# Select phase: the low half of each streamed tile formed by a negated copy and an accumulating DMA on the GpSimd queue, with the heads unrolled on GpSimd and VectorE

A Trainium2 kernel in raw Bass, reviewed for correctness before it was run.

## The reference

~~~python
import math
import jax, jax.numpy as jnp
from jax import lax
import numpy as np
D_MODEL = 1024
BATCH = 1
SEQ = 1024
DEPTH = 1
MEM_LEN = 256
C_CONV = D_MODEL
CONV_WIDTH = 31
SB_HEADS = 16
SB_HEAD_DIM = D_MODEL // SB_HEADS
D_ATT = SB_HEADS * SB_HEAD_DIM
N_BRANCHES = 2
D_IN = 2 * C_CONV + 3 * D_ATT + N_BRANCHES * D_MODEL
Q_BLOCK = 128
XA_HEADS = 4
XA_HEAD_DIM = D_MODEL // XA_HEADS
PEER_HEADS = 8
PEER_KEYS = 128
PEER_EXPERTS = PEER_KEYS * PEER_KEYS
PEER_QDIM = 256
PEER_HALF = PEER_QDIM // 2
PEER_TOPK = 16
TOK_BLOCK = 128
EPS = 1e-6
kernel_name = "hybrid_conv_stickbreak_peer_block"
def rms_norm(x, g):
    xf = x.astype(jnp.float32)
    xf = xf * lax.rsqrt(jnp.mean(xf * xf, axis=-1, keepdims=True) + EPS)
    return (xf * g.astype(jnp.float32)).astype(x.dtype)
def layer_norm(x, g, b):
    xf = x.astype(jnp.float32)
    mu = jnp.mean(xf, axis=-1, keepdims=True)
    var = jnp.mean(jnp.square(xf - mu), axis=-1, keepdims=True)
    y = (xf - mu) * lax.rsqrt(var + EPS)
    return (y * g.astype(jnp.float32) + b.astype(jnp.float32)).astype(x.dtype)
def conformer_conv(glu_in, dw_w, dw_b, ln_g, ln_b, w_proj):
    a, gt = jnp.split(glu_in, 2, axis=-1)
    u = a * jax.nn.sigmoid(gt)
    y = lax.conv_general_dilated(
        u, dw_w[:, None, :], window_strides=(1,),
        padding=[(CONV_WIDTH - 1, 0)],
        dimension_numbers=('NWC', 'WIO', 'NWC'),
        feature_group_count=C_CONV) + dw_b
    y = jax.nn.silu(layer_norm(y, ln_g, ln_b))
    return y @ w_proj
def stick_breaking_attention(q, k, v):
    b, s, h, dh = q.shape
    n_blk = s // Q_BLOCK
    kt = k.transpose(0, 2, 1, 3)
    vt = v.transpose(0, 2, 1, 3)
    qb = q.reshape(b, n_blk, Q_BLOCK, h, dh).transpose(1, 0, 3, 2, 4)
    starts = jnp.arange(n_blk, dtype=jnp.int32) * Q_BLOCK
    key_pos = jnp.arange(s, dtype=jnp.int32)
    scale = 1.0 / math.sqrt(dh)
    def block(args):
        q_blk, t0 = args
        z = jnp.einsum('bhqd,bhkd->bhqk', q_blk, kt).astype(jnp.float32) * scale
        q_pos = t0 + jnp.arange(Q_BLOCK, dtype=jnp.int32)
        causal = key_pos[None, :] < q_pos[:, None]
        log_1m = jnp.where(causal, -jax.nn.softplus(z), 0.0)
        after = lax.cumsum(log_1m, axis=3, reverse=True) - log_1m
        w = jnp.where(causal, jnp.exp(jax.nn.log_sigmoid(z) + after), 0.0)
        return jnp.einsum('bhqk,bhkd->bhqd', w.astype(vt.dtype), vt)
    o = lax.map(block, (qb, starts))
    return o.transpose(1, 0, 3, 2, 4).reshape(b, s, h * dh)
def memory_cross_attention(h, m, w_xq, w_xkv, w_xo):
    b, s, _ = h.shape
    m_len = m.shape[1]
    q = (h @ w_xq).reshape(b, s, XA_HEADS, XA_HEAD_DIM)
    kv = (m @ w_xkv).reshape(b, m_len, 2, XA_HEADS, XA_HEAD_DIM)
    k, v = kv[:, :, 0], kv[:, :, 1]
    sc = jnp.einsum('bshd,bmhd->bhsm', q, k).astype(jnp.float32) / math.sqrt(XA_HEAD_DIM)
    p = jax.nn.softmax(sc, axis=-1).astype(v.dtype)
    o = jnp.einsum('bhsm,bmhd->bshd', p, v).reshape(b, s, D_MODEL)
    return o @ w_xo
def peer_ffn(h, w_pq, sub_keys, u_emb, v_emb):
    b, s, d = h.shape
    q = (h @ w_pq).reshape(b, s, PEER_HEADS, 2, PEER_HALF)
    sc = jnp.einsum('bshpc,pnc->bshpn', q, sub_keys).astype(jnp.float32)
    top_v, top_i = lax.top_k(sc, PEER_TOPK)
    cand = (top_v[..., 0, :, None] + top_v[..., 1, None, :]).reshape(
        b, s, PEER_HEADS, PEER_TOPK * PEER_TOPK)
    best_v, best_i = lax.top_k(cand, PEER_TOPK)
    i1 = jnp.take_along_axis(top_i[..., 0, :], best_i // PEER_TOPK, axis=-1)
    i2 = jnp.take_along_axis(top_i[..., 1, :], best_i % PEER_TOPK, axis=-1)
    expert = i1 * PEER_KEYS + i2
    gate = jax.nn.softmax(best_v, axis=-1)
    n_blk = s // TOK_BLOCK
    def to_blocks(a):
        return a.reshape(b, n_blk, TOK_BLOCK, *a.shape[2:]).swapaxes(0, 1)
    def block(args):
        h_blk, e_blk, g_blk = args
        u = u_emb[e_blk]
        a = jnp.einsum('bthkd,btd->bthk', u, h_blk).astype(jnp.float32)
        act = (jax.nn.gelu(a) * g_blk).astype(h_blk.dtype)
        return jnp.einsum('bthk,bthkd->btd', act, v_emb[e_blk])
    out = lax.map(block, (to_blocks(h), to_blocks(expert), to_blocks(gate)))
    return out.swapaxes(0, 1).reshape(b, s, d)
def setup_inputs(seed: int = 0) -> dict:
    key = jax.random.key(seed)
    ks = jax.random.split(key, 26)
    def nrm(k, shape, scale):
        return jax.random.normal(k, shape, jnp.float32) * scale
    def gain(k, shape):
        return 1.0 + 0.01 * jax.random.normal(k, shape, jnp.float32)
    L = DEPTH
    return {
        "x": nrm(ks[0], (BATCH, SEQ, D_MODEL), 1.0),
        "mem": nrm(ks[1], (BATCH, MEM_LEN, D_MODEL), 1.0),
        "norm_mix_g": gain(ks[2], (L, D_MODEL)),
        "w_in": nrm(ks[3], (L, D_MODEL, D_IN), D_MODEL ** -0.5),
        "b_gate": nrm(ks[4], (L, N_BRANCHES * D_MODEL), 0.1),
        "conv_dw_w": nrm(ks[5], (L, CONV_WIDTH, C_CONV), CONV_WIDTH ** -0.5),
        "conv_dw_b": nrm(ks[6], (L, C_CONV), 0.02),
        "conv_ln_g": gain(ks[7], (L, C_CONV)),
        "conv_ln_b": nrm(ks[8], (L, C_CONV), 0.02),
        "w_conv_out": nrm(ks[9], (L, C_CONV, D_MODEL), C_CONV ** -0.5),
        "w_attn_out": nrm(ks[10], (L, D_ATT, D_MODEL), D_ATT ** -0.5),
        "w_out": nrm(ks[11], (L, D_MODEL, D_MODEL), D_MODEL ** -0.5),
        "norm_xattn_g": gain(ks[12], (L, D_MODEL)),
        "norm_mem_g": gain(ks[13], (L, D_MODEL)),
        "w_xq": nrm(ks[14], (L, D_MODEL, D_MODEL), D_MODEL ** -0.5),
        "w_xkv": nrm(ks[15], (L, D_MODEL, 2 * D_MODEL), D_MODEL ** -0.5),
        "w_xo": nrm(ks[16], (L, D_MODEL, D_MODEL), D_MODEL ** -0.5),
        "norm_ffn_g": gain(ks[17], (L, D_MODEL)),
        "w_peer_q": nrm(ks[18], (L, D_MODEL, PEER_HEADS * PEER_QDIM), D_MODEL ** -0.5),
        "peer_sub_keys": nrm(ks[19], (L, 2, PEER_KEYS, PEER_HALF), PEER_HALF ** -0.5),
        "peer_u": nrm(ks[20], (L, PEER_EXPERTS, D_MODEL), D_MODEL ** -0.5),
        "peer_v": nrm(ks[21], (L, PEER_EXPERTS, D_MODEL), PEER_HEADS ** -0.5),
        "norm_final_g": gain(ks[22], (D_MODEL,)),
    }
def reference(x, mem, norm_mix_g, w_in, b_gate, conv_dw_w, conv_dw_b, conv_ln_g, conv_ln_b,
              w_conv_out, w_attn_out, w_out, norm_xattn_g, norm_mem_g, w_xq, w_xkv, w_xo,
              norm_ffn_g, w_peer_q, peer_sub_keys, peer_u, peer_v, norm_final_g):
    b, s, _ = x.shape
    splits = [2 * C_CONV, 2 * C_CONV + D_ATT, 2 * C_CONV + 2 * D_ATT, 2 * C_CONV + 3 * D_ATT]
    for l in range(DEPTH):
        h = rms_norm(x, norm_mix_g[l])
        proj = h @ w_in[l]
        conv_in, q, k, v, gate_logits = jnp.split(proj, splits, axis=-1)
        gates = jax.nn.sigmoid(gate_logits + b_gate[l])
        g_conv, g_attn = jnp.split(gates, 2, axis=-1)
        conv_out = conformer_conv(conv_in, conv_dw_w[l], conv_dw_b[l],
                                  conv_ln_g[l], conv_ln_b[l], w_conv_out[l])
        attn = stick_breaking_attention(q.reshape(b, s, SB_HEADS, SB_HEAD_DIM),
                                        k.reshape(b, s, SB_HEADS, SB_HEAD_DIM),
                                        v.reshape(b, s, SB_HEADS, SB_HEAD_DIM))
        attn_out = attn @ w_attn_out[l]
        x = x + (g_conv * conv_out + g_attn * attn_out) @ w_out[l]
        h = rms_norm(x, norm_xattn_g[l])
        m = rms_norm(mem, norm_mem_g[l])
        x = x + memory_cross_attention(h, m, w_xq[l], w_xkv[l], w_xo[l])
        h = rms_norm(x, norm_ffn_g[l])
        x = x + peer_ffn(h, w_peer_q[l], peer_sub_keys[l], peer_u[l], peer_v[l])
    return rms_norm(x, norm_final_g)
_drawn_inputs = setup_inputs
def setup_inputs(seed=0):
    import zlib
    import numpy as np
    out = dict(_drawn_inputs(seed))
    spreads = {}
    factors = {'norm_mix_g': 4.025,
     'conv_ln_g': 5.307,
     'conv_ln_b': 3.843,
     'norm_xattn_g': 8.0,
     'norm_mem_g': 8.0,
     'norm_ffn_g': 26.352,
     'norm_final_g': 31.792}
    for name, (base, spread) in spreads.items():
        noise = np.random.default_rng([zlib.crc32(name.encode()), seed]).standard_normal(out[name].shape)
        drawn = base * np.exp(spread * noise) if base else spread * noise
        out[name] = __import__('jax').numpy.asarray(drawn.astype(out[name].dtype))
    for name, factor in factors.items():
        out[name] = (out[name] * factor).astype(out[name].dtype)
    return out
~~~

## The kernel before

This version passed the check below.

Parts that the change does not touch are left out, as marked.

~~~python
from contextlib import ExitStack
import numpy as np
import concourse.bass as bass
from concourse import mybir
P = 128
D = 1024
T = 1024
M = 256
NC = D // P
NT = T // P
H = 512
TAPS = 31
PAD = TAPS - 1
PAIRS_PER_HEAD = 6
QUERY_AT = 3
TAIL_PAIRS = 5
SELECT_TILES = 92
SB_HD = 64
XH = 4
PH = 8
KEYS = 128
TOPK = 16
EPS = 1e-6
LOWEST = -3.4028235e38
GATE_SCALE = 32768.0
GT = 3
HALF = (384, 256)
TD = sum(HALF)
DENSE = (slice(0, HALF[0]), slice(HALF[0], TD))
ND = NT - GT
SECTIONS = ((0, 0, 1, 16), (16, 1, 2, 8), (32, 3, 4, 4), (48, 7, 9, 2))
CANDIDATES = 66
TILE_AT = (0, 128, 256, 512, 640, 384, 768, 896)
SLOTS = 8
# ... lines 35 to 38 left out
ALU = mybir.AluOpType
ACT = mybir.ActivationFunctionType
AX = mybir.AxisListType
ds = bass.ds
class Phase:
# ... lines 44 to 47 left out
    def sb(self, name, shape, dt=F32):
        return self.tensors.enter_context(self.nc.sbuf_tensor(f"{self.tag}_{name}", shape, dt))
    def at(self, name, shape, dt, offset):
        return self.nc.alloc_sbuf_tensor_at(f"{self.tag}_{name}", shape, dt, offset=offset)
    def ps(self, name, shape):
        return self.tensors.enter_context(self.nc.psum_tensor(f"{self.tag}_{name}", shape, F32))
    def sem(self, name, start=0):
        self.sems.append(self.nc.alloc_semaphore(name=f"{self.tag}_{name}"))
# ... lines 56 to 142 left out
def mixer_phase(nc, carry, front, wide, weights, y_total, gates, xT, gain, wstream, w_next, conv_w, y_out, attn_out, gate_out, gate_consts):
    with Phase(nc, "mix") as m:
        NW = 7
        CHUNKS = NC * NW
        GROUPS = [(c, h) for c in (0, 1, 2, 3, 4, 5, "turn", 6) for h in range(2)]
        NG = len(GROUPS)
        NB = NG // 2
# ... lines 150 to 219 left out
        NCELL = len(cells)
        col0 = [max(0, kb - 4 * qh) * P for qh, kb in cells]
        masked = [kb >= 4 * qh for qh, kb in cells]
        NMASK = sum(masked)
# ... lines 224 to 235 left out
        PLACES = 2 * (NCELL - 1)
# ... lines 237 to 243 left out
        TAPS_AT = [(0, 2)] + [(1, 2)] * 9 + [(1, 1), (0, 0)]
        LAST_TAPS_AT = [(0, 1)] + [(1, 1)] * 7 + [(0, 0)] * 4
        EARLY = TAPS - sum(map(sum, LAST_TAPS_AT))
# ... lines 247 to 258 left out
        ATTN_HIGH_AT = {i: i - 1 for i in range(1, NC)}
        ATTN_LOW_AT = {i: i - 2 for i in range(2, NC + 1)}
        NEXT_AT = (1, 9)
        BEGIN_AT = {i: i - 3 for i in range(3, NC + 2)}
        QK_SCALE = (float(SB_HD) ** -0.5, 1.0)
# ... lines 264 to 709 left out
class Memory:
    SIZE = 29 * 1024
# ... lines 712 to 718 left out
def merge_phase(nc, carry, front, wide, weights, y_total, gates, memory, xT, y_in, gate_in, wstream, half_out, x_out,
                memT, mem_gain, x_gain, w_next):
    with Phase(nc, "merge") as m:
# ... lines 722 to 945 left out
        def _(dve):
# ... lines 947 to 1000 left out
            def convolution(n, i, s):
# ... lines 1002 to 1005 left out
                nc.vector.tensor_tensor(flat(alo[:, ds(n - NC, 1)]), part[:, s], flat(ahi[:, ds(n - NC, 1)]).bitcast(F32),
                                        ALU.subtract).then_inc(mlo_made, 1)
            pairs(dve, convolution, NC // 2, NC)
            dve.wait_ge(x_loaded, 16)
            def sum_square(i):
                hs = slice(i % 2 * H, i % 2 * H + H)
                dve.wait_ge(x_squared, i + 1)
                if i >= 4:
                    dve.wait_ge(x_summed, i - 3)
                nc.vector.tensor_tensor(x_total[:, hs], x_total[:, hs], x_square[:, i % 2, 0:H], ALU.add).then_inc(x_summed, 1)
            for k in range(NC):
                n = 2 * NC + k
# ... lines 1018 to 1020 left out
                for h in range(2):
                    x = xy[:, k, h * H:h * H + H]
                    dve.wait_ge(group_done, n * 2 + (h + 1))
                    nc.vector.tensor_tensor(x, x, banks[:, 2 * (n % 2) + h], ALU.add).then_inc(bank_read, 1)
                    if 2 * k + h >= 3:
                        sum_square(2 * k + h - 1)
# ... lines 1027 to 1039 left out
def cross_attention_phase(nc, carry, front, wide, weights, memory, pairs, x_in, wstream, x_out, pairs_in, keysT, ffn_gain):
    with Phase(nc, "xattn") as m:
        HC = NC // XH
        MT = M // P
        S = NT // 2
        STEPS = XH * S
# ... lines 1046 to 1053 left out
        SLOTS = [(w.raw[:, 0], w.hi[:, 0], w.lo[:, 0], w.loaded[0]), (w.raw[:, 1], w.hi[:, 1], w.lo[:, 1], w.loaded[1]),
# ... lines 1055 to 1087 left out
        KV = 2 * NC
# ... lines 1089 to 1092 left out
        def keys_high(act, n):
            raw, high, _, loaded = SLOTS[slot_of(n)]
            act.wait_ge(loaded, n // 3 * 16 + 16)
            nc.scalar.activation(high[:], raw[:], ACT.Copy).then_inc(w.hi_made, 1)
        def keys_low(eng, of, n):
            raw, high, low, _ = SLOTS[slot_of(n)]
            eng.wait_ge(w.hi_made, n + 1)
            of.tensor_tensor(low[:], raw[:], high[:].bitcast(F32), ALU.subtract).then_inc(w.lo_made, 1)
        @block.sync
        def _(sync):
            sync.dma_start(x_in[:, NC - 1], xq[:, NC - 1]).then_inc(last_stored, 16)
            for n in range(4, KV + 2):
                raw, _, _, loaded = SLOTS[slot_of(n)]
                sync.wait_ge(w.lo_made, n - 2)
                sync.dma_start(raw[:], wstream[n]).then_inc(loaded, 16)
            def weights(i0, i1):
# ... lines 1109 to 1115 left out
            for i in range(2):
                sync.dma_start(pairs.raw[:, 2 * i:2 * i + 2].rearrange("p b n -> p (b n)"),
                               pairs_in[i].rearrange("p a c n -> p (a c n)")).then_inc(pair_loaded[i], 16)
            sync.dma_start(pairs.keys[:], keysT).then_inc(consts_loaded, 16)
            sync.dma_start(pairs.gain[:], ffn_gain).then_inc(consts_loaded, 16)
# ... lines 1121 to 1127 left out
        def _(pool):
            nc.gpsimd.memset(pairs.ones[:], 1.0).then_inc(ones_made, 1)
            nc.gpsimd.affine_select(out=ident[:], in_=ones[:], pattern=[[-1, P]], compare_op=ALU.is_equal, fill=0.0,
                                    base=0, channel_multiplier=1).then_inc(made, 1)
            pool.wait_ge(w.lo_made, KV)
            with pool.Fori(NC, 3 * NC // 2 + 1) as i:
                for s in range(2):
# ... lines 1135 to 1147 left out
        def _(pe):
# ... lines 1149 to 1187 left out
            pe.wait_ge(v_made, NC)
            def turn(u):
                pe.wait_ge(prob_made, 2 * u + 2)
                if u >= 2:
# ... lines 1192 to 1230 left out
        def _(act):
# ... lines 1232 to 1234 left out
            def values(k):
                act.wait_ge(v_turned, k + 1)
                nc.scalar.activation(v[:, :, k * P:k * P + P], turned[:, k % 2, :, 0:P], ACT.Copy).then_inc(v_made, 1)
            H_HIGH_AT = 5
            for n in range(KV):
# ... lines 1240 to 1257 left out
            with act.Fori(NC, 3 * NC // 2) as i:
                for s in range(2):
                    n = i * 2 + s
                    for h in range(2):
                        act.wait_ge(group_done, n * 2 + (h + 1 - KV))
                        nc.scalar.activation(xq[:, ds(n - KV, 1), h * H:h * H + H].rearrange("p a t -> p (a t)"), gemm[:, h],
                                             ACT.Copy, scale=1.0 / 16).then_inc(bank_read, 1)
                    w.split_high(act, n + 2, i - 2, s)
            def copy_turned(u):
# ... lines 1267 to 1269 left out
                s = u % S
                nc.scalar.activation(pT[:, :, 2 * s * P:2 * s * P + 2 * P], turned[:, u % 2], ACT.Copy).then_inc(pT_made, 1)
            def outputs_high(hd):
                for g in range(2 * HC):
# ... lines 1274 to 1309 left out
        def _(dve):
# ... lines 1311 to 1315 left out
            def h_low(k):
                dve.wait_ge(hhi_made, k + 1)
                nc.vector.tensor_tensor(hlo[:, k], xq[:, k], hhi[:, k].bitcast(F32), ALU.subtract).then_inc(hlo_made, 1)
            dve.wait_ge(sum_done, 1)
            norm.start(nc, dve, [(slice(h * H, h * H + H), out[:, h]) for h in range(2)], lambda h: sum_read[h])
# ... lines 1321 to 1364 left out
            def sum_square(i):
                hs = slice(i % 2 * H, i % 2 * H + H)
                dve.wait_ge(x_squared, i + 1)
                if i >= 4:
                    dve.wait_ge(x_summed, i - 3)
                nc.vector.tensor_tensor(x_total[:, hs], x_total[:, hs], sq[:, i % 2, 0:H], ALU.add).then_inc(x_summed, 1)
            for k in range(NC):
                for h in range(2):
                    x = xq[:, k, h * H:h * H + H]
                    dve.wait_ge(group_done, (3 * NC + k) * 2 + (h + 1 - KV))
                    nc.vector.tensor_tensor(x, x, gemm[:, h], ALU.add).then_inc(bank_read, 1)
                    if 2 * k + h >= 3:
                        sum_square(2 * k + h - 1)
            sum_square(2 * NC - 1)
class PairBuffers:
    SIZE = 43 * 1024
    def __init__(self, m, at):
        KB = 1024
# ... lines 1383 to 1388 left out
class Picks:
    def __init__(self, m, at, front_at):
        KB = 1024
# ... lines 1392 to 1395 left out
        self.rows = [m.at(f"rows{t}", [P, PH * TOPK], U32, at + (5632, 7680, 34304)[t]) for t in range(GT)]
        kept_at = front_at + 16 * TD
        self.coef = m.at("coef", [P, GT, PH * TOPK], F32, kept_at)
        self.row = m.at("row", [P, GT, PH * TOPK], U32, kept_at + GT * PH * TOPK * 4)
        self.small_at = at + 101888
class TileProducts:
    def __init__(self, m, nc, pairs, h_hi, h_lo, out, pairs_in):
        self.nc, self.out, self.pairs_in = nc, out, pairs_in
        self.h_hi, self.h_lo = h_hi, h_lo
        m.sb("tiles", [P, 12 * 1024])
        assert (nc.sbuf_base + 31) // 32 * 32 == pairs.at + 48 * 1024
        m.sb("pairs", [P, pairs.SIZE // 4])
        self.raw_low, self.raw, self.hi = pairs.raw_low, pairs.raw, pairs.hi
        self.ps = m.ps("products", [P, 4, H])
        self.loaded = [m.sem(f"tile_loaded{s}", start=16) for s in range(4)]
        self.hi_made, self.lo_made = m.sem("tile_hi_made", start=4), m.sem("tile_lo_made", start=4)
        self.done = m.sem("product_done")
        self.read = m.sem("product_read")
        self.freed = [m.sem(f"out_freed{c}", start=1) for c in range(2)]
    def dense(self, c):
        return self.out[:, c, 0:TD]
    def load(self, sync, x):
        sync.wait_ge(self.done, 2 * x - 6)
        sync.dma_start(self.raw[:, x % 4], self.pairs_in[x // 2, :, x % 2].rearrange("p c n -> p (c n)")
                       ).then_inc(self.loaded[x % 4], 16)
    def high(self, act, x, turn, s):
        act.wait_ge(self.loaded[s], turn * 16 + 16)
        act.wait_ge(self.done, x * 2 - 6)
        self.nc.scalar.activation(self.hi[:, s], self.raw[:, s], ACT.Copy).then_inc(self.hi_made, 1)
    def low(self, dve, x, s):
        dve.wait_ge(self.hi_made, x + 1)
        self.nc.vector.tensor_tensor(self.raw_low[:, s], self.raw[:, s], self.hi[:, s].bitcast(F32), ALU.subtract
                                     ).then_inc(self.lo_made, 1)
    def term(self, s, h, k, width):
        kp = slice(k * P, k * P + P)
        b = k // 4 * 2 + h
        return (self.hi[:, s, kp], self.raw_low[:, s, kp], self.h_hi[:, b, k % 4, 0:width], self.h_lo[:, b, k % 4, 0:width])
    def first_pair(self, pe, made):
        for k in range(NC):
            pe.wait_ge(made, k + 1)
            for c in range(4):
                mm = three_pass(self.nc, self.ps[:, c], [self.term(c // 2, c % 2, k, H)], first=(k == 0), last=(k == NC - 1))
                if k == NC - 1:
                    mm.then_inc(self.done, 1)
    def product(self, pe, x, s, h, width):
        if h == 0:
            pe.wait_ge(self.lo_made, x + 1)
        pe.wait_ge(self.read, x * 2 + (h - 3))
        bank = 2 * (s % 2) + h
        mm = three_pass(self.nc, self.ps[:, bank, 0:width], [self.term(s, h, k, width) for k in range(NC)])
        mm.then_inc(self.done, 1)
    def take(self, act, n, x, c, h, kind):
        act.wait_ge(self.done, x * 2 + (h + 1))
        if h == 0:
            act.wait_ge(self.freed[c], n * 16 + 1)
        if kind is None:
            self.nc.scalar.activation(self.out[:, c, DENSE[h]], self.ps[:, 2 * c + h, 0:HALF[h]], ACT.Gelu_apprx_tanh
                                      ).then_inc(self.read, 1)
        else:
            self.nc.scalar.activation(self.out[:, c, h * H:h * H + H], self.ps[:, 2 * c + h], ACT.Copy).then_inc(self.read, 1)
def pair_kinds():
    kinds = [0]
# ... lines 1458 to 1461 left out
def select_phase(nc, h_hi, h_lo, front, pairs, tiles, picks, tail_stored, x_out, pairs_in, a_out, x2t, u_stream, u_rows):
    with Phase(nc, "select") as m:
        K = TOPK
        KINDS = pair_kinds()
        N = len(KINDS)
# ... lines 1467 to 1529 left out
        PICKS = GT * K
        def heads(eng, body):
            body(0, True, False)
            with eng.Fori(1, PH - 1) as hd:
                body(hd, False, False)
            body(PH - 1, False, True)
        def pair_of(hd, i):
            return hd * PAIRS_PER_HEAD + (1 + i)
        def tile_of(hd, j):
            return hd * (2 * PAIRS_PER_HEAD) + (2 + j), hd * (PAIRS_PER_HEAD // 2) + (2 + j) // 4, (2 + j) % 4
        def kind_of(i, last):
            return 0 if i == QUERY_AT and not last else None
        @block.sync
        def _(sync):
            sync.dma_start(x_out[:, NC - 1], xT[:, NC - 1]).then_inc(x_stored, 16)
            u = 0
            for n, kind in enumerate(KINDS):
                for c in range(2):
# ... lines 1548 to 1555 left out
                    if kind is None:
                        sync.wait_ge(pr.read, 2 * x + 2)
                        sync.dma_start(a_out[u], pr.dense(c)).then_inc(pr.freed[c] if n < N - 1 else tail_stored, 16)
                        u += 1
            sync.wait_ge(dotted, SLOTS + PH * PICKS)
            sync.dma_start(tiles.raw[1][:], u_stream[1]).then_inc(ahead_loaded[1], 16)
            for c in range(2):
                sync.wait_ge(pr.freed[c], 16 * (N - 1) + 1)
            for i in range(2):
                sync.wait_ge(ahead_loaded[i], 16)
        @block.gpsimd
        def _(pool):
            nc.gpsimd.iota(iota16[:], pattern=[[1, K]], base=0, channel_multiplier=0,
                           allow_small_or_imprecise_dtypes=True).then_inc(made, 1)
            nc.gpsimd.iota(fifteen[:].rearrange("p t k -> p (t k)"), pattern=[[0, NT * K]], base=K - 1, channel_multiplier=0).then_inc(made, 1)
            pool.wait_ge(x2t_stored, 16)
            def fetch(hd, k):
                t, j, s = k % GT, k // GT, k % SLOTS
                if k == 0:
                    pool.wait_ge(rows_made, hd * (2 * GT) + 2 * GT)
                pool.wait_ge(dotted, hd * PICKS + (k + 1))
                pool.sem_inc(slot_held, 1)
                nc.gpsimd.indirect_dma_start(picks.slots[s][:], None, u_rows,
                                             bass.IndirectOffsetOnAxis(row_now[:, t, j:j + 1], 0)).then_inc(row_loaded[s], 16)
            def body(hd, first, last):
                if not first:
                    for k in range(PICKS):
                        fetch(hd - 1, k)
            heads(pool, body)
            for k in range(PICKS):
                fetch(PH - 1, k)
            pool.wait_ge(tile_high, 1)
            nc.gpsimd.tensor_tensor(tiles.lo[0][:], tiles.raw[0][:], tiles.hi[0][:].bitcast(F32), ALU.subtract
                                    ).then_inc(tile_low, 1)
        @block.tensor
        def _(pe):
            for h in range(2):
                nc.tensor.matmul(pr.ps[:, h], ones[:], x_total[:, h * H:h * H + H], start=True, stop=True).then_inc(sum_done, 1)
            def cross(g, turned_sem, copied):
                if g >= 2:
                    pe.wait_ge(copied, g - 1)
                for k in range(NC):
                    mm = nc.tensor.transpose(across[:, g % 2, k * P:k * P + P], xT[:, k, TILE_AT[ND + g]:TILE_AT[ND + g] + P], ident[:])
                mm.then_inc(turned_sem, 1)
            for g in range(GT):
                cross(g, x_turned, x_copied)
# ... lines 1602 to 1607 left out
            def scores(n, hd):
# ... lines 1609 to 1612 left out
                for c in range(2):
                    pe.wait_ge(pr.read, n * 4 + (2 * c + 2))
                    for t in range(NT):
                        mm = nc.tensor.matmul(scps[:, c, t], out[:, c, TILE_AT[t]:TILE_AT[t] + P], keys[:, c], start=True, stop=True)
                    mm.then_inc(pr.freed[c], 16)
            def turn(g):
                r, b = g // 2, g % 2
                if g >= 4:
                    pe.wait_ge(high_read, g - 3)
                for x in range(HALF[b] // P):
                    mm = nc.tensor.transpose(turned[:, g % 4, x * P:x * P + P],
                                             res[:, r, HALF[0] // P * b + x].rearrange("p h k -> p (h k)"), ident[:])
                mm.then_inc(turn_done, 1)
            def body(hd, first, last):
                for j in range(2 * PAIRS_PER_HEAD):
                    x, _, s = tile_of(hd, j)
                    i = j // 2
                    for h in range(2):
                        pr.product(pe, x, s, h, HALF[h] if kind_of(i, last) is None else H)
                        if h == 0 and j == 0 and first:
                            scores(0, 0)
                        if h == 0 and j == 2 * QUERY_AT + 2 and not last:
                            scores(pair_of(hd, QUERY_AT), hd + 1)
            heads(pe, body)
            for j in range(2 * TAIL_PAIRS):
                x = 2 * (N - TAIL_PAIRS) + j
                for h in range(2):
                    pr.product(pe, x, x % 4, h, HALF[h])
                if j == 2:
                    pe.wait_ge(sc_made, 2 * PH)
                    pe.wait_ge(hit_summed, PH + 1)
                    for g in range(4):
                        turn(g)
                if j == 4:
                    pe.wait_ge(gate_made, PH + 1)
                    for g in range(4, 6):
                        turn(g)
        @block.scalar
        def _(act):
            nc.scalar.preload_act_table_set("natural_log_exp_and_others")
            for h in range(2):
                norms[h].root(nc, act)
            for g in range(GT):
# ... lines 1656 to 1672 left out
            def copy_scores(hd):
                for c in range(2):
                    act.wait_ge(pr.freed[c], hd * (16 * PAIRS_PER_HEAD) + ((16 * (QUERY_AT + 1 - PAIRS_PER_HEAD)) + 17)
                                if not (isinstance(hd, int) and hd == 0) else 17)
                    act.wait_ge(index16, hd * 16 + 1)
                    nc.scalar.activation(sc[:, c], scps[:, c], ACT.Copy).then_inc(sc_made, 1)
            def exponent(hd):
                act.wait_ge(shift_made, hd + 1)
                nc.scalar.activation(expv[:], shifted[:], ACT.Exp).then_inc(exp_made, 1)
            def body(hd, first, last):
                for j in range(2 * PAIRS_PER_HEAD):
                    i = j // 2
# ... lines 1685 to 1693 left out
            def turned_high(g):
                r, b = g // 2, g % 2
                act.wait_ge(turn_done, g + 1)
                nc.scalar.activation(parts[:, r, DENSE[b]], turned[:, g % 4, 0:HALF[b]].unsqueeze(2).to_broadcast([P, HALF[b], 2]), ACT.Copy,
                                     scale=(1.0, 1.0, GATE_SCALE)[r]).then_inc(high_read, 1)
            for j in range(2 * TAIL_PAIRS):
                x = 2 * (N - TAIL_PAIRS) + j
# ... lines 1701 to 1709 left out
                tile(x // 2, x, x % 2, None, following)
            act.wait_ge(kept, PH)
            nc.scalar.activation(dots_of[:], dots_of[:], ACT.Gelu_apprx_tanh).then_inc(bent, 1)
            for i in range(2):
# ... lines 1714 to 1719 left out
        def _(dve):
# ... lines 1721 to 1728 left out
            def h_low(k):
                dve.wait_ge(hhi_made, k + 1)
                b = k // 4 * 2
                tt(h_lo[:, b:b + 2, k % 4], xT[:, k].rearrange("p (n t) -> p n t", n=2), h_hi[:, b:b + 2, k % 4].bitcast(F32),
                   ALU.subtract).then_inc(hlo_made, 1)
            dve.wait_ge(made, 2)
            dve.wait_ge(x_turned, GT)
# ... lines 1736 to 1744 left out
            NU = len(units)
            def gates(hd):
                dve.wait_ge(exp_made, hd + 1)
                nc.vector.tensor_reduce(total[:], expv[:], AX.X, ALU.add).then_inc(gate_step, 1)
                dve.wait_ge(gate_step, hd * 2 + 1)
                nc.vector.reciprocal(inv[:], total[:]).then_inc(gate_step, 1)
# ... lines 1751 to 1766 left out
            def candidates():
                for at, row, rows, width in SECTIONS:
                    tt(cand[:, :, at:at + rows * width].rearrange("p t (a b) -> p t a b", b=width),
                       top[:, 0, :, row:row + rows].unsqueeze(3).to_broadcast([P, NT, rows, width]),
                       top[:, 1, :, 0:width].unsqueeze(2).to_broadcast([P, NT, rows, width]), ALU.add).then_inc(cand_made, 1)
            def candidate_best(a, b):
                for t in range(a, b):
# ... lines 1774 to 1784 left out
            def positions(hd):
                tt(shifted[:], best[:], best[:, :, 0:1].to_broadcast([P, NT, K]), ALU.subtract).then_inc(shift_made, 1)
                dve.wait_ge(cindex8, hd * NT + NT)
                dve.wait_ge(cindex16, hd * NT + NT)
# ... lines 1789 to 1795 left out
                dve.wait_ge(partf_made, hd * 5 + 1)
                nc.vector.tensor_scalar(rowf[:, 0], rowf[:, 0], -17.0, 0.0, ALU.add, ALU.max).then_inc(partf_made, 1)
                dve.wait_ge(partf_made, hd * 5 + 2)
                nc.vector.scalar_tensor_tensor(out=rowf[:, 1], in0=rowf[:, 1], scalar=-5.0, in1=rowf[:, 0], op0=ALU.add, op1=ALU.max
# ... lines 1800 to 1817 left out
            def hits_halve(hd):
                dve.wait_ge(hit_step, hd * 4 + 2)
                tt(halved, hit[:, :, :, 0:8], hit[:, :, :, 8:16], ALU.add).then_inc(hit_step, 1)
            def hits_quarter(hd):
                dve.wait_ge(hit_step, hd * 4 + 3)
                tt(quartered, halved[:, :, :, 0:4], halved[:, :, :, 4:8], ALU.add).then_inc(hit_step, 1)
            def hits_sum(hd):
                dve.wait_ge(hit_step, hd * 4 + 4)
                nc.vector.tensor_reduce(res[:, 0:2, :, ds(hd, 1), :].rearrange("p r t a k -> p r t (a k)"),
                                        quartered.rearrange("p (r t) a b -> p r t a b", r=2), AX.X, ALU.add).then_inc(hit_summed, 1)
            def rows(hd):
                dve.wait_ge(hit_summed, hd + 2)
# ... lines 1830 to 1832 left out
                        nc.vector.scalar_tensor_tensor(out=dst, in0=one, scalar=float(KEYS), in1=two, op0=ALU.mult, op1=ALU.add
                                                       ).then_inc(rows_made, 1)
            def dots(hd, a, b):
                for k in range(a, b):
                    t, j, s = k % GT, k // GT, k % SLOTS
                    dve.wait_ge(row_loaded[s], hd * (16 * PICKS // SLOTS) + (16 * (k // SLOTS) + 16))
                    nc.vector.scalar_tensor_tensor(out=picks.slots[s][:], in0=picks.slots[s][:], scalar=1.0, in1=picks.h[:, t],
                                                   op0=ALU.mult, op1=ALU.mult, accum_out=dot_now[:, t, j:j + 1]).then_inc(dotted, 1)
            def keep(hd):
                dve.wait_ge(dotted, hd * PICKS + (PICKS + SLOTS))
                nc.vector.tensor_copy(dots_of[:, :, ds(hd * K, K)], dot_now[:]).then_inc(kept, 1)
            def body(hd, first, last):
                def some(a, b):
                    if not first:
                        dots(hd - 1, a, b)
                def low(j):
                    if not first or j >= 2:
                        x, _, s = tile_of(hd, j)
                        pr.low(dve, x, s)
                alone(dve, sc_made, hd * 2 + 2)
                first_best(0, 16)
                alone(dve, first8, hd * NU + NU)
                find_and_cut(0, 8)
                some(0, 3)
                low(0)
                find_and_cut(8, 16)
                alone(dve, cut8, hd * NU + NU)
                some(3, 6)
                low(1)
                second_best(0, 16)
                some(6, 9)
                alone(dve, last8, hd * NU + NU)
                find_second(0, 8)
                some(9, 12)
                low(2)
                find_second(8, 16)
                dve.wait_ge(index8, hd * NU + NU)
                alone(dve, index16, hd * NU + NU + 1)
                some(12, 15)
                low(3)
                candidates()
                some(15, 18)
                nc.vector.tensor_copy(idxf[:], idx[:]).then_inc(idxf_made, 1)
                alone(dve, cand_made, hd * len(SECTIONS) + len(SECTIONS))
                some(18, 21)
                low(4)
                candidate_best(0, 8)
                some(21, 24)
                alone(dve, cfirst8, hd * NT + NT)
                candidate_cut(0, 4)
                some(24, 27)
                low(5)
                candidate_cut(4, 8)
                some(27, 30)
                low(6)
                if not first:
                    gates(hd - 1)
                alone(dve, ccut8, hd * NT + NT)
                candidate_second(0, 8)
                some(30, 33)
                low(7)
                alone(dve, clast8, hd * NT + NT)
                candidate_find(0, 8)
                some(33, 36)
                low(8)
                positions(hd)
                hits(hd)
                some(36, 39)
                hits_index(hd)
                some(39, 42)
                low(9)
                hits_halve(hd)
                some(42, 45)
                low(10)
                hits_quarter(hd)
                some(45, 48)
                low(11)
                hits_sum(hd)
                if not first:
                    keep(hd - 1)
                rows(hd)
            heads(dve, body)
            def turned_low(g):
                b = g % 2
                dve.wait_ge(high_read, g + 1)
                hs = DENSE[b]
                nc.vector.scalar_tensor_tensor(out=parts[:, 3, hs], in0=turned[:, g % 4, 0:HALF[b]].unsqueeze(2).to_broadcast([P, HALF[b], 2]),
                                               scalar=GATE_SCALE, in1=parts[:, 2, hs], op0=ALU.mult, op1=ALU.subtract
                                               ).then_inc(low_read, 1)
            def tail_low(j):
                x = 2 * (N - TAIL_PAIRS) + j
                pr.low(dve, x, x % 4)
            for j in range(2 * TAIL_PAIRS):
                tail_low(j)
                dots(PH - 1, 4 * j, 4 * j + 4)
                if j == 1:
                    gates(PH - 1)
            turned_low(4)
            turned_low(5)
            dots(PH - 1, 8 * TAIL_PAIRS, PICKS)
            keep(PH - 1)
            dve.wait_ge(bent, 1)
            dve.wait_ge(gate_made, PH + 1)
            for t in range(GT):
                tt(picks.coef[:, t], dots_of[:, t], res[:, 2, ND + t].rearrange("p h k -> p (h k)"), ALU.mult).then_inc(coef_made, 1)
                nc.vector.tensor_copy(picks.row[:, t], picks.rows[t][:]).then_inc(coef_made, 1)
class FirstTiles:
    ROOM = 35 * 1024
    def __init__(self, m, at):
# ... lines 1942 to 1946 left out
class Experts1:
# ... lines 1948 to 1961 left out
    def store(self, sync, tile0, n, h):
        sync.wait_ge(self.gelu, 2 * n + h + 1)
        s = (2 * n + h) % 3
        sync.dma_start(self.a_out[tile0 + n, :, DENSE[h]], self.out[s][:, 0:HALF[h]]).then_inc(self.stored[s], 16)
    def split_high(self, act, n):
        act.wait_ge(self.loaded[n % 3], n // 3 * 16 + 16)
        if n >= 2:
            act.wait_ge(self.done, 2 * (n - 2) + 2)
        self.nc.scalar.activation(self.hi[n % 2][:], self.raw[n % 3][:], ACT.Copy).then_inc(self.hi_made, 1)
    def split_low(self, pool, n):
        pool.wait_ge(self.hi_made, n + 1)
        self.nc.gpsimd.tensor_tensor(self.lo[n % 3][:], self.raw[n % 3][:], self.hi[n % 2][:].bitcast(F32), ALU.subtract
                                     ).then_inc(self.lo_made, 1)
    def product(self, pe, n, h):
        pe.wait_ge(self.lo_made, n + 1)
        if n:
            pe.wait_ge(self.gelu, 2 * n + h - 1)
# ... lines 1979 to 1982 left out
    def activate(self, act, n, h):
        act.wait_ge(self.done, 2 * n + h + 1)
        s, before = (2 * n + h) % 3, (2 * n + h) // 3
        if before:
            act.wait_ge(self.stored[s], 16 * before)
        self.nc.scalar.activation(self.out[s][:, 0:HALF[h]], self.ps[:, h, 0:HALF[h]], ACT.Gelu_apprx_tanh).then_inc(self.gelu, 1)
def spread_value_phase(nc, h_hi, h_lo, tiles, picks, tail_stored, h_hi_at, front, front_at, u_stream, a_out, g_out, x_in, v_stream, final_gain, out,
                       v_rows, x2t, gain_rows, picked_out):
    with Phase(nc, "spread") as m:
        B = 16
        NB = B // 4
        STEPS = P // B
        N = ND * STEPS
        PER = (7, 7, 7, 7, 8)
        FIRST, BETWEEN = 5, 3
        TILES = KEYS - SELECT_TILES
        NS = 4
        REST = 2 * PER[ND - 1] - FIRST - BETWEEN
# ... lines 2001 to 2015 left out
        E = 4
        NG = KEYS // E
        NQ = 4
        QC = NC // NQ
        QG = 2 * QC
        SG = NQ * QG
        AG = SG // 2
        KB = 1024
# ... lines 2024 to 2034 left out
        VALUE = (384, 256)
# ... lines 2036 to 2042 left out
        LAST_MADE = (tuple(range(NC)), (0, 2, 1, 4, 3, 6, 5, 7))
        LAST_ADDED = (tuple(range(NC)), (0, 2, 1, 3, 4, 6, 5, 7))
# ... lines 2045 to 2076 left out
        def order(tt, half, step):
# ... lines 2078 to 2085 left out
            for n, h in rest:
                half(n, h)
        def groups(eng, body, last, first=True):
            if first:
                body(0, 0)
# ... lines 2091 to 2094 left out
        KT = 4096
        SV = 4 * GT
# ... lines 2097 to 2112 left out
        def _(sync):
# ... lines 2114 to 2124 left out
            def beside(half):
                if half == -1:
# ... lines 2127 to 2129 left out
                    for h in range(2):
                        sync.dma_start(x_first[:, DENSE[h]], x_in[:, 1, H * h:H * h + HALF[h]]).then_inc(x_loaded[0], 16)
                    load_tile(0, ds(0, 1), None)
                    load_values(0, ds(0, 1), None)
# ... lines 2134 to 2153 left out
            for q in range(1, NQ):
                for h in range(2):
                    part = slice(q * QC, q * QC + QC)
                    sync.dma_start(acc[:, part, DENSE[h]], x_in[:, part, H * h:H * h + HALF[h]]).then_inc(x_loaded[q], 16)
            for h in range(2):
                sync.dma_start(acc[:, 0, DENSE[h]], x_in[:, 0, H * h:H * h + HALF[h]]).then_inc(x_rest, 16)
            for s in range(3):
                sync.wait_ge(ex.stored[s], 16 * (2 * TILES // 3))
# ... lines 2162 to 2182 left out
        def _(pool):
# ... lines 2184 to 2188 left out
            pool.wait_ge(g_done, N * NB)
            def fetch(g, par, s):
                if s == 0:
                    pool.wait_ge(listed, g * 2 + 2)
# ... lines 2193 to 2209 left out
        def _(dve):
# ... lines 2211 to 2236 left out
            def split(g, par, e):
                dve.wait_ge(ahi_made, g * E + (e + 1))
                split_low(nc.vector, alo[par][:, e], act[:, e], ahi[par][:, e]).then_inc(alo_made, 1)
            def add(g, w):
                k, h = w // QG * QC + w % 2, w // 2 % 2
                dve.wait_ge(o_done, g * SG + (2 * SG + w + 1))
# ... lines 2243 to 2245 left out
            def weigh_pick(g, par, s):
# ... lines 2247 to 2251 left out
                nc.vector.scalar_tensor_tensor(out=y[:, t], in0=v_slots[s][:], scalar=coef_of[:, par, t, j:j + 1],
                                               in1=y[:, t], op0=ALU.mult, op1=ALU.add).then_inc(picked, 1)
            def low(g, q):
                dve.wait_ge(vhi_made, g * NQ + (q + 1))
# ... lines 2256 to 2283 left out
            def sum_square(h, k):
                dve.wait_ge(squared[h], k + 1)
                if k >= 2:
                    dve.wait_ge(summed[h], k - 1)
                nc.vector.tensor_tensor(total_of[h], total_of[h], square_of[h][:, k % 2], ALU.add).then_inc(summed[h], 1)
            def finish(h, k):
                nc.vector.scalar_tensor_tensor(out=acc[:, k, token_half[h]], in0=acc[:, k, token_half[h]], scalar=g_sb[:, k:k + 1],
                                               in1=norms[h].rstd, op0=ALU.mult, op1=ALU.mult).then_inc(y_made, 1)
            LOWS = (7, 10, 14)
            PICKED = (0, 1, 2, 3, 3, 4, 4, 5, 5, 6, 6, 6, 6, 8, 10, 10, 12)
# ... lines 2294 to 2478 left out
def build(nc, a, out, picked_out):
    def scratch(name, shape):
        return nc.dram_tensor(name, shape, F32).ap()
# ... lines 2482 to 2485 left out
    with ExitStack() as tensors:
        front_at = (nc.sbuf_base + 31) // 32 * 32
        front = tensors.enter_context(nc.sbuf_tensor("front", [P, 11264], F32))
# ... lines 2489 to 2503 left out
        h_hi, h_lo = [tensors.enter_context(nc.sbuf_tensor(name, [P, 4, 4, H], F32R)) for name in ("h_hi", "h_lo")]
# ... lines 2505 to 2511 left out
def kernel(x, mem, norm_mix_g, w_in, b_gate, conv_dw_w, conv_dw_b, conv_ln_g, conv_ln_b,
# ... lines 2513 to 2529 left out
    arrays = {
# ... lines 2531 to 2548 left out
        "gain_rows": np.tile(np.asarray(norm_final_g)[None], (P, 1)),
# ... lines 2550 to 2554 left out
    aps = {n: nc.dram_tensor(n, list(t.shape), F32, kind="ExternalInput").ap() for n, t in arrays.items()}
    out = nc.dram_tensor("out", [P, NC, TD], F32, kind="ExternalOutput").ap()
    picked_out = nc.dram_tensor("picked_out", [GT, P, D], F32, kind="ExternalOutput").ap()
# ... lines 2558 to 2564 left out
~~~

## The change

The select phase splits each streamed pair tile into a rounded high part and a residual for three-pass matmuls. The change takes the residual subtraction off VectorE. ScalarE writes the negated high part over the raw tile, and GpSimd issues a DMA that adds the original tile from DRAM, leaving raw minus high in place. GpSimd interleaves these DMAs with its row fetches, TensorE waits on one completion semaphore per slot, and the head loops on GpSimd and VectorE are unrolled, on GpSimd so that tile indices are constants.

~~~diff
--- before.py
+++ after.py
@@ -1407,9 +1407,10 @@
         m.sb("pairs", [P, pairs.SIZE // 4])
         self.raw_low, self.raw, self.hi = pairs.raw_low, pairs.raw, pairs.hi
         self.ps = m.ps("products", [P, 4, H])
         self.loaded = [m.sem(f"tile_loaded{s}", start=16) for s in range(4)]
-        self.hi_made, self.lo_made = m.sem("tile_hi_made", start=4), m.sem("tile_lo_made", start=4)
+        self.hi_made, self.turned = m.sem("tile_hi_made", start=4), m.sem("tile_turned", start=4)
+        self.low_loaded = [m.sem(f"tile_low_loaded{s}", start=16) for s in range(4)]
         self.done = m.sem("product_done")
         self.read = m.sem("product_read")
         self.freed = [m.sem(f"out_freed{c}", start=1) for c in range(2)]
     def dense(self, c):
@@ -1421,12 +1422,14 @@
     def high(self, act, x, turn, s):
         act.wait_ge(self.loaded[s], turn * 16 + 16)
         act.wait_ge(self.done, x * 2 - 6)
         self.nc.scalar.activation(self.hi[:, s], self.raw[:, s], ACT.Copy).then_inc(self.hi_made, 1)
-    def low(self, dve, x, s):
-        dve.wait_ge(self.hi_made, x + 1)
-        self.nc.vector.tensor_tensor(self.raw_low[:, s], self.raw[:, s], self.hi[:, s].bitcast(F32), ALU.subtract
-                                     ).then_inc(self.lo_made, 1)
+        act.wait_ge(self.hi_made, x + 1)
+        self.nc.scalar.activation(self.raw_low[:, s], self.hi[:, s].bitcast(F32), ACT.Copy, scale=-1.0).then_inc(self.turned, 1)
+    def low(self, pool, x):
+        pool.wait_ge(self.turned, x + 1)
+        self.nc.gpsimd.dma_start(self.raw[:, x % 4], self.pairs_in[x // 2, :, x % 2].rearrange("p c n -> p (c n)"),
+                                 accum_op=ALU.add).then_inc(self.low_loaded[x % 4], 16)
     def term(self, s, h, k, width):
         kp = slice(k * P, k * P + P)
         b = k // 4 * 2 + h
         return (self.hi[:, s, kp], self.raw_low[:, s, kp], self.h_hi[:, b, k % 4, 0:width], self.h_lo[:, b, k % 4, 0:width])
@@ -1436,11 +1439,11 @@
             for c in range(4):
                 mm = three_pass(self.nc, self.ps[:, c], [self.term(c // 2, c % 2, k, H)], first=(k == 0), last=(k == NC - 1))
                 if k == NC - 1:
                     mm.then_inc(self.done, 1)
-    def product(self, pe, x, s, h, width):
+    def product(self, pe, x, turn, s, h, width):
         if h == 0:
-            pe.wait_ge(self.lo_made, x + 1)
+            pe.wait_ge(self.low_loaded[s], turn * 16 + 16)
         pe.wait_ge(self.read, x * 2 + (h - 3))
         bank = 2 * (s % 2) + h
         mm = three_pass(self.nc, self.ps[:, bank, 0:width], [self.term(s, h, k, width) for k in range(NC)])
         mm.then_inc(self.done, 1)
@@ -1576,15 +1579,22 @@
                 pool.wait_ge(dotted, hd * PICKS + (k + 1))
                 pool.sem_inc(slot_held, 1)
                 nc.gpsimd.indirect_dma_start(picks.slots[s][:], None, u_rows,
                                              bass.IndirectOffsetOnAxis(row_now[:, t, j:j + 1], 0)).then_inc(row_loaded[s], 16)
+            FETCHED = (0, 8, 12, 16, 20, 24, 28, 32, 36, 40, 44, 48, 48)
             def body(hd, first, last):
-                if not first:
-                    for k in range(PICKS):
-                        fetch(hd - 1, k)
-            heads(pool, body)
-            for k in range(PICKS):
-                fetch(PH - 1, k)
+                for j in range(2 * PAIRS_PER_HEAD):
+                    if not first or j >= 2:
+                        pr.low(pool, tile_of(hd, j)[0])
+                    if not first:
+                        for k in range(FETCHED[j], FETCHED[j + 1]):
+                            fetch(hd - 1, k)
+            for hd in range(PH):
+                body(hd, hd == 0, hd == PH - 1)
+            for j in range(2 * TAIL_PAIRS):
+                pr.low(pool, 2 * (N - TAIL_PAIRS) + j)
+                for k in range(5 * j, min(5 * j + 5, PICKS)):
+                    fetch(PH - 1, k)
             pool.wait_ge(tile_high, 1)
             nc.gpsimd.tensor_tensor(tiles.lo[0][:], tiles.raw[0][:], tiles.hi[0][:].bitcast(F32), ALU.subtract
                                     ).then_inc(tile_low, 1)
         @block.tensor
@@ -1624,21 +1634,21 @@
                                              res[:, r, HALF[0] // P * b + x].rearrange("p h k -> p (h k)"), ident[:])
                 mm.then_inc(turn_done, 1)
             def body(hd, first, last):
                 for j in range(2 * PAIRS_PER_HEAD):
-                    x, _, s = tile_of(hd, j)
+                    x, turn_of, s = tile_of(hd, j)
                     i = j // 2
                     for h in range(2):
-                        pr.product(pe, x, s, h, HALF[h] if kind_of(i, last) is None else H)
+                        pr.product(pe, x, turn_of, s, h, HALF[h] if kind_of(i, last) is None else H)
                         if h == 0 and j == 0 and first:
                             scores(0, 0)
                         if h == 0 and j == 2 * QUERY_AT + 2 and not last:
                             scores(pair_of(hd, QUERY_AT), hd + 1)
             heads(pe, body)
             for j in range(2 * TAIL_PAIRS):
                 x = 2 * (N - TAIL_PAIRS) + j
                 for h in range(2):
-                    pr.product(pe, x, x % 4, h, HALF[h])
+                    pr.product(pe, x, x // 4, x % 4, h, HALF[h])
                 if j == 2:
                     pe.wait_ge(sc_made, 2 * PH)
                     pe.wait_ge(hit_summed, PH + 1)
                     for g in range(4):
@@ -1844,87 +1854,68 @@
             def body(hd, first, last):
                 def some(a, b):
                     if not first:
                         dots(hd - 1, a, b)
-                def low(j):
-                    if not first or j >= 2:
-                        x, _, s = tile_of(hd, j)
-                        pr.low(dve, x, s)
                 alone(dve, sc_made, hd * 2 + 2)
                 first_best(0, 16)
                 alone(dve, first8, hd * NU + NU)
                 find_and_cut(0, 8)
                 some(0, 3)
-                low(0)
                 find_and_cut(8, 16)
                 alone(dve, cut8, hd * NU + NU)
                 some(3, 6)
-                low(1)
                 second_best(0, 16)
                 some(6, 9)
                 alone(dve, last8, hd * NU + NU)
                 find_second(0, 8)
                 some(9, 12)
-                low(2)
                 find_second(8, 16)
                 dve.wait_ge(index8, hd * NU + NU)
                 alone(dve, index16, hd * NU + NU + 1)
                 some(12, 15)
-                low(3)
                 candidates()
                 some(15, 18)
                 nc.vector.tensor_copy(idxf[:], idx[:]).then_inc(idxf_made, 1)
                 alone(dve, cand_made, hd * len(SECTIONS) + len(SECTIONS))
                 some(18, 21)
-                low(4)
                 candidate_best(0, 8)
                 some(21, 24)
                 alone(dve, cfirst8, hd * NT + NT)
                 candidate_cut(0, 4)
                 some(24, 27)
-                low(5)
                 candidate_cut(4, 8)
                 some(27, 30)
-                low(6)
                 if not first:
                     gates(hd - 1)
                 alone(dve, ccut8, hd * NT + NT)
                 candidate_second(0, 8)
                 some(30, 33)
-                low(7)
                 alone(dve, clast8, hd * NT + NT)
                 candidate_find(0, 8)
                 some(33, 36)
-                low(8)
                 positions(hd)
                 hits(hd)
                 some(36, 39)
                 hits_index(hd)
                 some(39, 42)
-                low(9)
                 hits_halve(hd)
                 some(42, 45)
-                low(10)
                 hits_quarter(hd)
                 some(45, 48)
-                low(11)
                 hits_sum(hd)
                 if not first:
                     keep(hd - 1)
                 rows(hd)
-            heads(dve, body)
+            for hd in range(PH):
+                body(hd, hd == 0, hd == PH - 1)
             def turned_low(g):
                 b = g % 2
                 dve.wait_ge(high_read, g + 1)
                 hs = DENSE[b]
                 nc.vector.scalar_tensor_tensor(out=parts[:, 3, hs], in0=turned[:, g % 4, 0:HALF[b]].unsqueeze(2).to_broadcast([P, HALF[b], 2]),
                                                scalar=GATE_SCALE, in1=parts[:, 2, hs], op0=ALU.mult, op1=ALU.subtract
                                                ).then_inc(low_read, 1)
-            def tail_low(j):
-                x = 2 * (N - TAIL_PAIRS) + j
-                pr.low(dve, x, x % 4)
             for j in range(2 * TAIL_PAIRS):
-                tail_low(j)
                 dots(PH - 1, 4 * j, 4 * j + 4)
                 if j == 1:
                     gates(PH - 1)
             turned_low(4)
~~~

## The check

The check is the build for the chip, then a run in the instruction-level simulator with its race detector on. The run must end, and the outputs must be finite and agree with the reference within bounds. The ways it can end:

A. it passes
B. a data race: two accesses to the same memory (SBUF, PSUM or DRAM) that nothing orders, a PSUM bank conflict among them
C. a semaphore race: a wait that different increments can meet, or an increment or clear that is not ordered with a wait and can change what the wait sees
D. deadlock or hang: instructions wait on each other for ever, whether the build finds the cycle, the simulator stops, or the run times out
E. NaN or inf turns up in an output or on the way
F. wrong values: finite, but they differ from the reference by more than the check allows
G. a read of memory that was never written or still holds another tile's data, or an access out of bounds
H. the build refuses the kernel: no space, an operand or instruction that the hardware rules do not allow, or a check of the builder such as low-precision accumulation
I. the chip stops the program with an error

## The review, before the run

**Slot lifetime.** `raw_low` must share memory with `raw`. `PairBuffers.SIZE` is 43 KiB, and three separate 16 KiB arrays would not fit. For tile x the writers of the slot run in this order:
- The sync load waits `done >= 2*x - 6`. `done` rises by two per tile, so tile x-4 has been fully read.
- ScalarE reads `raw` into `hi` after `loaded[s]`.
- ScalarE then waits `hi_made >= x + 1` before overwriting `raw_low`. That closes its own write-after-read.
- GpSimd waits `turned >= x + 1` and starts the accumulate.
- TensorE waits `low_loaded[s]`, which also covers `hi` transitively.

No other access touches those bytes while the accumulate reads and writes them.

**Counts.** `hi_made` and `turned` start at 4, so x = 4 waits for 5. `low_loaded[s]` starts at 16 and x = 4 has turn 1, so it waits for 32, the start value plus one DMA's 16. In the loop, x = 12·hd + 2 + j gives x//4 = 3·hd + (2+j)//4, as `tile_of` returns. The tail uses x//4 and x%4 directly. Only one DMA per slot is in flight: tile x+4 cannot reach its accumulate before TensorE has finished tile x. Tiles 2 and 3 use turn 0 and pass on the start value. `if not first or j >= 2` starts the accumulates at x = 4.

**Fetch schedule.** `FETCHED` has 13 entries ending at 48, so every k in 0..47 is fetched once per head. The tail does five per step, with `min(5 * j + 5, PICKS)` ending at 48.

**Deadlock in the heads.** Fetch k needs dot k-8. Before `low(j)`, GpSimd has issued fetches up to 4j+3, so `low(j)` needs dots through 4j-5. The old VectorE order put `low(j)` later: after dot 11 for j = 2 and dot 26 for j = 5. The reverse edge is that dot k needs the lows issued before fetch k. This is tighter only at dots 0–2, 20, 24–26, 28–29, 32, 40–41 and 44. Only other dots lie between each of these and the old place of that low, and the shown ScalarE waits do not name dots.

`copy_scores(hd+1)` needs `index16`, which needs dots below 12 and hence only `low(1)`. `positions(hd)` needs dots below 36 and hence `low(7)`.

**Deadlock in the tail.** `low(98+j)` needs dots through 5j-9. Fetch 47 needs dot 39, which precedes `turned_low(4)`. `gates(PH - 1)` needs dots below 8, so only the second tail low. The order stays acyclic.

**Least trusted place.** `pool.wait_ge(x2t_stored, 16)` now stands ahead of every accumulate, where before it gated the fetches. If the elided sync lines placed that store behind a load for x >= 8 or a `pr.read` wait for x >= 4, sync and GpSimd would wait on each other. The source is transposed at the start of the phase (`cross(g, x_turned, x_copied)`), so an early store is much more likely.

**Build rules.** The Trainium skill, DMA: Bandwidth & Descriptors, allows per-element accumulate only on the GpSimd path, and this DMA is on it. Source and destination are both used as fp32 through the `raw` view, so there is no cast. The matmul operand `raw_low` still has an F32R writer, the ScalarE copy. The fp32 DMA into the alias already existed as `load`. Four more semaphores is a small addition.

**Numerics.** Negating an already rounded value is exact, and raw minus high is exact in fp32. Any rounding that the PE applies to the residual is negligible.

**Lost ordering.** Removing the lows removes implicit VectorE-to-TensorE ordering. `turn` still waits `hit_summed` and `gate_made`, `copy_scores` waits `index16`, and `exponent` waits `shift_made`, which follows `gates(hd-1)`. `row_now` is rewritten only after all 48 rows have loaded.

**Unrolling.** `body` was already called with integers for the first and last heads, so `ds(hd, 1)` and the wait formulas hold.

Chances: A 77%, B 4%, C 2%, D 7%, E 1%, F 3%, G 1%, H 4%, I 1%.

Forecast: A

## The result

The version read memory that it had not written, or went out of bounds.

~~~text
RuntimeError: Attempt to read data for sbuf tensor shared_raw_50 (id: 10) accessed memory that's potentially conflicting with
  - shared_raw_low_49 (line 51, 
~~~

## The repair

A later version passed the same check. Against the failing version:

~~~diff
--- before.py
+++ after.py
@@ -1403,52 +1403,52 @@
         self.nc, self.out, self.pairs_in = nc, out, pairs_in
         self.h_hi, self.h_lo = h_hi, h_lo
         m.sb("tiles", [P, 12 * 1024])
         assert (nc.sbuf_base + 31) // 32 * 32 == pairs.at + 48 * 1024
         m.sb("pairs", [P, pairs.SIZE // 4])
         self.raw_low, self.raw, self.hi = pairs.raw_low, pairs.raw, pairs.hi
         self.ps = m.ps("products", [P, 4, H])
         self.loaded = [m.sem(f"tile_loaded{s}", start=16) for s in range(4)]
         self.hi_made, self.turned = m.sem("tile_hi_made", start=4), m.sem("tile_turned", start=4)
-        self.low_loaded = [m.sem(f"tile_low_loaded{s}", start=16) for s in range(4)]
+        self.low_loaded = [m.sem(f"tile_low_loaded{s}") for s in range(4)]
         self.done = m.sem("product_done")
         self.read = m.sem("product_read")
         self.freed = [m.sem(f"out_freed{c}", start=1) for c in range(2)]
     def dense(self, c):
         return self.out[:, c, 0:TD]
     def load(self, sync, x):
         sync.wait_ge(self.done, 2 * x - 6)
         sync.dma_start(self.raw[:, x % 4], self.pairs_in[x // 2, :, x % 2].rearrange("p c n -> p (c n)")
                        ).then_inc(self.loaded[x % 4], 16)
     def high(self, act, x, turn, s):
         act.wait_ge(self.loaded[s], turn * 16 + 16)
         act.wait_ge(self.done, x * 2 - 6)
         self.nc.scalar.activation(self.hi[:, s], self.raw[:, s], ACT.Copy).then_inc(self.hi_made, 1)
         act.wait_ge(self.hi_made, x + 1)
         self.nc.scalar.activation(self.raw_low[:, s], self.hi[:, s].bitcast(F32), ACT.Copy, scale=-1.0).then_inc(self.turned, 1)
     def low(self, pool, x):
         pool.wait_ge(self.turned, x + 1)
-        self.nc.gpsimd.dma_start(self.raw[:, x % 4], self.pairs_in[x // 2, :, x % 2].rearrange("p c n -> p (c n)"),
+        self.nc.gpsimd.dma_start(self.raw_low[:, x % 4], self.pairs_in[x // 2, :, x % 2].rearrange("p c n -> p (c n)").bitcast(F32R),
                                  accum_op=ALU.add).then_inc(self.low_loaded[x % 4], 16)
     def term(self, s, h, k, width):
         kp = slice(k * P, k * P + P)
         b = k // 4 * 2 + h
         return (self.hi[:, s, kp], self.raw_low[:, s, kp], self.h_hi[:, b, k % 4, 0:width], self.h_lo[:, b, k % 4, 0:width])
     def first_pair(self, pe, made):
         for k in range(NC):
             pe.wait_ge(made, k + 1)
             for c in range(4):
                 mm = three_pass(self.nc, self.ps[:, c], [self.term(c // 2, c % 2, k, H)], first=(k == 0), last=(k == NC - 1))
                 if k == NC - 1:
                     mm.then_inc(self.done, 1)
     def product(self, pe, x, turn, s, h, width):
-        if h == 0:
-            pe.wait_ge(self.low_loaded[s], turn * 16 + 16)
+        if h == 0 and not (isinstance(x, int) and x < 4):
+            pe.wait_ge(self.low_loaded[s], turn * 16)
         pe.wait_ge(self.read, x * 2 + (h - 3))
         bank = 2 * (s % 2) + h
         mm = three_pass(self.nc, self.ps[:, bank, 0:width], [self.term(s, h, k, width) for k in range(NC)])
         mm.then_inc(self.done, 1)
     def take(self, act, n, x, c, h, kind):
         act.wait_ge(self.done, x * 2 + (h + 1))
         if h == 0:
             act.wait_ge(self.freed[c], n * 16 + 1)
         if kind is None:
~~~

## Which parts matter

Each of these was run through the same check:

- only the part of the repair at lines 1412 to 1412 (from `self.low_loaded = [m.sem(f"tile_low_loaded{s}", start=16) for s in ran`) of the failing version: read memory that it had not written, or went out of bounds, as before
- only the part of the repair at lines 1444 to 1445 (from `if h == 0:`) of the failing version: read memory that it had not written, or went out of bounds, as before
- the repair without its part at lines 1430 to 1430 (from `self.nc.gpsimd.dma_start(self.raw[:, x % 4], self.pairs_in[x // 2, :, `) of the failing version: read memory that it had not written, or went out of bounds, as before
- the repair without its part at lines 1444 to 1445 (from `if h == 0:`) of the failing version: deadlocked ("DeadlockException: Deadlock detected! / simulate(): machine quiescent with 5 timeline(s) still parked — deadlock: /   core 0 I-11662: parked on SemWait { wait: SyncWait { sync_type: semaphore, id: 111, ant_name: Some("select_product_done"), wait_mode: sem_ge_imm, wait_value: Some(6), wait_reg: None }, receive_overhead_ns: 0 }")

## Why

**The fault.** `raw` and `raw_low` are two tensors over shared bytes, each with its own name. The message prints both as separate tensors, `shared_raw_50` and `shared_raw_low_49`. The "line 51" in it falls, by the numbering, on the `alloc_sbuf_tensor_at` line in `at`. As the message reads, the simulator records which tensor last wrote a byte and refuses a read through another name.

The version before kept to that rule:
- `load` wrote `raw`.
- ScalarE and VectorE read `raw`.
- VectorE wrote `raw_low`, and TensorE read `raw_low`.
- The next `load` only wrote `raw`, which took the bytes back without reading them.

The change breaks it in two adjacent methods. `high` now ends with an activation that writes `self.raw_low[:, s]`. Then `low` issues `self.nc.gpsimd.dma_start(self.raw[:, x % 4], ..., accum_op=ALU.add)`. An accumulating DMA reads its destination before it writes it. That read goes through `raw`, while the bytes belong to `raw_low`.

The message names exactly this pair: the read is for `raw`, the conflict is with `raw_low`. The other shown read of `raw` in this phase's tile path, in `high`, follows a `load` into `raw`. A TensorE read would carry the names the other way round.

The first accumulate in code order is for tile 4: with hd = 0 and j = 2, `tile_of` gives x = 0 + (2 + 2). The message does not say which trip raised it.

**What removes it.** Line 1430 changes the destination to `self.raw_low[:, x % 4]` and bitcasts the source to F32R to match. ScalarE's write, the DMA's read and write, and TensorE's read then all use one name. The runs agree: the repair without line 1430 fails as before, and line 1412 alone or lines 1444–1445 alone do not help.

In the failing version TensorE would also have read `raw_low` after a write through `raw`. The run ended earlier, so it shows nothing about that read.

Line 1430 gives the simulator a consistent account of the data. It does not move the data, provided the two tensors coincide slot for slot. The layout lines are left out, so that is inferred.

**The semaphore lines.** Lines 1412 and 1444–1445 go together and have nothing to do with the message.
- Start 16 with a wait of `turn * 16 + 16` asks tile 4 for 32, by the arithmetic the start value plus one DMA's 16.
- Start 0 with a wait of `turn * 16` asks for 16, and the same DMA supplies it.

Changing one side only is wrong. With start 0 and the old wait, the run deadlocked:
- TensorE leaves `first_pair` with `done` at 4. Its next product is tile 2 (hd = 0, j = 0), whose turn is 0, so it waits for `low_loaded[2]` to reach 16.
- Slot 2's first accumulate is for tile 6. On the sync queue the load of tile 6 waits for `done >= 2 * 6 - 6`, which is 6.
- Only tile 2's two products raise `done` from 4 to 6.

The printed wait on `select_product_done` for 6 fits that load, though the line names no engine. The reverse half-change, start 16 with the new wait, would let tile 4 pass on the start value before its accumulate (not run).

**Not settled.** Line 1430 alone, with the old start and wait, keeps counts that the arithmetic supports, but it was not run. The Trainium skill, "DMA: Bandwidth & Descriptors", says that a DMA semaphore must be 0 at its first use. Yet `loaded`, which starts at 16, stays as it was in the passing version. Whether the F32R bitcast of the source is needed was not tested apart from the new destination. The same page says that a float32r destination always casts, so line 1430 changes the destination's dtype as well as its name.

## On a chip

Probably only the checker objects: the engines and the DMA work on addresses, and the waits on `turned` and `low_loaded` already order the negated copy, the accumulate and the matmuls. This rests on the code and on the inference that `raw` and `raw_low` coincide slot for slot; nothing shown ran on a chip. The start value of 16 for `low_loaded`, against the skill page's rule of 0 at first use, is a separate open point.

## The review in hindsight

The review saw the alias and passed over it. It began with "`raw_low` must share memory with `raw`" and later wrote "The fp32 DMA into the alias already existed as `load`." That second step went wrong. It took the accumulate to be another DMA write like `load`, but `accum_op=ALU.add` also reads its destination. The simulator does not refuse a plain write through either name, whereas a read must use the name that wrote last.

The review itself said that nothing else touches those bytes "while the accumulate reads and writes them", so the read was known. It was examined only for order, not for which tensor owned the bytes.

Setting two lines side by side would have shown it: `self.raw_low[:, s]` as the output in `high`, then `self.raw[:, x % 4]` as the accumulate's destination in `low`. The old code was the model, since there each read used the name of the last writer. G was given 1%.

The counts for `low_loaded` were right by the arithmetic, though no run tested them past the fault. The fetch schedule, the unrolled heads and the `x2t_stored` wait named as least trusted are unchanged by the repair, and that version passed.

## What to carry to other kernels

Where two tensors are laid over the same bytes, write down for each access the name it uses and whether it reads, and check that every read uses the name of the last writer. Correct semaphores do not settle this. An accumulating DMA reads its destination, so it cannot be judged by a plain load into the same place. When a semaphore's start value changes, change every wait on it together, as the deadlocked partial repair shows.
